# Deferred-norm cold start for the FFN (normalised copy parked in KT), split parameter load, and position-tiled matmuls at the end of the program

A Trainium2 kernel in raw Bass for eight cores, reviewed for correctness before it was run.

## The reference

~~~python
import jax, jax.numpy as jnp
from jax import lax
import numpy as np
D_MODEL = 1024
BATCH = 16
SEQ = 2048
DEPTH = 1
D_FF = 2816
N_HEADS = 8
QK_NOPE_DIM = 64
QK_ROPE_DIM = 32
QK_HEAD_DIM = QK_NOPE_DIM + QK_ROPE_DIM
V_HEAD_DIM = 64
Q_LORA_RANK = 384
KV_LORA_RANK = 256
CONV_DIM = 1024
CONV_WIDTH = 3
ROPE_THETA = 10000.0
Q_BLOCK = 128
NORM_EPS = 1e-6
ATTN_OUT_DIM = N_HEADS * V_HEAD_DIM
N_BRANCHES = 2
IN_SIZES = (Q_LORA_RANK, KV_LORA_RANK, QK_ROPE_DIM, CONV_DIM, CONV_DIM, CONV_DIM, D_MODEL, D_MODEL)
IN_DIM = sum(IN_SIZES)
IN_SPLITS = tuple(int(s) for s in np.cumsum(IN_SIZES)[:-1])
kernel_name = "hybrid_mla_shortconv_macaron_block"
def rmsnorm(x, gain):
    x32 = x.astype(jnp.float32)
    y = x32 * lax.rsqrt(jnp.mean(x32 * x32, axis=-1, keepdims=True) + NORM_EPS)
    return (y * gain.astype(jnp.float32)).astype(x.dtype)
def swiglu(h, w_gate, w_up, w_down):
    return (jax.nn.silu(h @ w_gate) * (h @ w_up)) @ w_down
def rope(t, positions):
    half = QK_ROPE_DIM // 2
    inv_freq = 1.0 / (ROPE_THETA ** (jnp.arange(half, dtype=jnp.float32) / half))
    ang = positions.astype(jnp.float32)[..., None] * inv_freq
    ang = ang.reshape(ang.shape[:2] + (1,) * (t.ndim - 3) + (half,))
    cos, sin = jnp.cos(ang).astype(t.dtype), jnp.sin(ang).astype(t.dtype)
    t1, t2 = t[..., :half], t[..., half:]
    return jnp.concatenate([t1 * cos - t2 * sin, t1 * sin + t2 * cos], axis=-1)
def causal_block_attention(q, k, v):
    b, s, h, dq = q.shape
    nb = s // Q_BLOCK
    scale = QK_HEAD_DIM ** -0.5
    q_blocks = q.reshape(b, nb, Q_BLOCK, h, dq).transpose(1, 0, 2, 3, 4)
    key_pos = jnp.arange(s)
    def one_block(args):
        qb, blk = args
        scores = jnp.einsum('bqhd,bkhd->bhqk', qb, k).astype(jnp.float32) * scale
        q_pos = blk * Q_BLOCK + jnp.arange(Q_BLOCK)
        mask = key_pos[None, :] <= q_pos[:, None]
        scores = jnp.where(mask[None, None], scores, -1e30)
        p = jax.nn.softmax(scores, axis=-1).astype(v.dtype)
        return jnp.einsum('bhqk,bkhd->bqhd', p, v)
    out = lax.map(one_block, (q_blocks, jnp.arange(nb)))
    return out.transpose(1, 0, 2, 3, 4).reshape(b, s, h * V_HEAD_DIM)
def setup_inputs(seed: int = 0) -> dict:
    key = jax.random.key(seed)
    ks = jax.random.split(key, 32)
    def w(k, shape, fan_in):
        return jax.random.normal(k, shape, jnp.float32) * fan_in ** -0.5
    def gain(k, n):
        return 1.0 + 0.02 * jax.random.normal(k, (n,), jnp.float32)
    positions = jnp.broadcast_to(jnp.arange(SEQ, dtype=jnp.int32)[None, :], (BATCH, SEQ))
    return {
        "x": jax.random.normal(ks[0], (BATCH, SEQ, D_MODEL), jnp.float32),
        "positions": positions,
        "ffn1_norm": gain(ks[1], D_MODEL),
        "ffn1_w_gate": w(ks[2], (D_MODEL, D_FF), D_MODEL),
        "ffn1_w_up": w(ks[3], (D_MODEL, D_FF), D_MODEL),
        "ffn1_w_down": w(ks[4], (D_FF, D_MODEL), D_FF),
        "mix_norm": gain(ks[5], D_MODEL),
        "w_in": w(ks[6], (D_MODEL, IN_DIM), D_MODEL),
        "gate_bias": 0.01 * jax.random.normal(ks[7], (N_BRANCHES * D_MODEL,), jnp.float32),
        "q_a_norm": gain(ks[8], Q_LORA_RANK),
        "w_uq": w(ks[9], (Q_LORA_RANK, N_HEADS * QK_HEAD_DIM), Q_LORA_RANK),
        "kv_a_norm": gain(ks[10], KV_LORA_RANK),
        "w_uk": w(ks[11], (KV_LORA_RANK, N_HEADS * QK_NOPE_DIM), KV_LORA_RANK),
        "w_uv": w(ks[12], (KV_LORA_RANK, N_HEADS * V_HEAD_DIM), KV_LORA_RANK),
        "q_head_norm": gain(ks[13], QK_HEAD_DIM),
        "k_head_norm": gain(ks[14], QK_HEAD_DIM),
        "w_proj_attn": w(ks[15], (ATTN_OUT_DIM, D_MODEL), ATTN_OUT_DIM),
        "conv_w": w(ks[16], (CONV_WIDTH, CONV_DIM), CONV_WIDTH),
        "w_proj_conv": w(ks[17], (CONV_DIM, D_MODEL), CONV_DIM),
        "w_out": w(ks[18], (D_MODEL, D_MODEL), D_MODEL),
        "ffn2_norm": gain(ks[19], D_MODEL),
        "ffn2_w_gate": w(ks[20], (D_MODEL, D_FF), D_MODEL),
        "ffn2_w_up": w(ks[21], (D_MODEL, D_FF), D_MODEL),
        "ffn2_w_down": w(ks[22], (D_FF, D_MODEL), D_FF),
    }
def reference(x, positions, ffn1_norm, ffn1_w_gate, ffn1_w_up, ffn1_w_down,
              mix_norm, w_in, gate_bias, q_a_norm, w_uq, kv_a_norm, w_uk, w_uv,
              q_head_norm, k_head_norm, w_proj_attn, conv_w, w_proj_conv, w_out,
              ffn2_norm, ffn2_w_gate, ffn2_w_up, ffn2_w_down):
    b, s, _ = x.shape
    for _layer in range(DEPTH):
        x = x + 0.5 * swiglu(rmsnorm(x, ffn1_norm), ffn1_w_gate, ffn1_w_up, ffn1_w_down)
        h = rmsnorm(x, mix_norm)
        proj = h @ w_in
        q_lat, kv_lat, k_rope_raw, xc, gB, gC, gate_logits = jnp.split(proj, IN_SPLITS, axis=-1)[:7] + []  if False else jnp.split(proj, IN_SPLITS, axis=-1)[:7]
        gate_logits = proj[..., IN_SPLITS[-1]:] if False else jnp.concatenate([gate_logits, proj[..., IN_SPLITS[-1]:]], axis=-1)
        q = (rmsnorm(q_lat, q_a_norm) @ w_uq).reshape(b, s, N_HEADS, QK_HEAD_DIM)
        c_kv = rmsnorm(kv_lat, kv_a_norm)
        k_nope = (c_kv @ w_uk).reshape(b, s, N_HEADS, QK_NOPE_DIM)
        v = (c_kv @ w_uv).reshape(b, s, N_HEADS, V_HEAD_DIM)
        k_rope = jnp.broadcast_to(k_rope_raw[:, :, None, :], (b, s, N_HEADS, QK_ROPE_DIM))
        k = jnp.concatenate([k_nope, k_rope], axis=-1)
        q = rmsnorm(q, q_head_norm)
        k = rmsnorm(k, k_head_norm)
        q = jnp.concatenate([q[..., :QK_NOPE_DIM], rope(q[..., QK_NOPE_DIM:], positions)], axis=-1)
        k = jnp.concatenate([k[..., :QK_NOPE_DIM], rope(k[..., QK_NOPE_DIM:], positions)], axis=-1)
        y_a = causal_block_attention(q, k, v) @ w_proj_attn
        u = gC * xc
        up = jnp.pad(u, ((0, 0), (CONV_WIDTH - 1, 0), (0, 0)))
        z = conv_w[0] * up[:, :s] + conv_w[1] * up[:, 1:s + 1] + conv_w[2] * up[:, 2:s + 2]
        y_b = (gB * z) @ w_proj_conv
        gates = jax.nn.sigmoid(gate_logits + gate_bias)
        merged = gates[..., :D_MODEL] * y_a + gates[..., D_MODEL:] * y_b
        x = x + merged @ w_out
        x = x + 0.5 * swiglu(rmsnorm(x, ffn2_norm), ffn2_w_gate, ffn2_w_up, ffn2_w_down)
    return x
~~~

## The kernel before

This version passed the check below.

Parts that the change does not touch are left out, as marked.

~~~python
import math
import numpy as np
import concourse.bass as bass
import concourse.mybir as mybir
from concourse.bass_utils import run_bass_kernel_spmd
F32 = mybir.dt.float32
BF16 = mybir.dt.bfloat16
I32 = mybir.dt.int32
AF = mybir.ActivationFunctionType
ALU = mybir.AluOpType
AX = mybir.AxisListType
NCORES = 8
S = 2048
D = 1024
DFF = 2816
NH = 8
DQK = 96
QL = 384
KVL = 256
TOK = 4096
G = 512
TPG = G // 128
NG = TOK // G
GPS = S // G
NTILE = TOK // 128
NFC = DFF // 128
EPS = 1e-6
NSLOT = 4
SLOTF = 5632
SM_SHIFT = math.sqrt(96.0)
KR = [(0, 4), (4, 11), (11, 22)]
NDELAY = 2
P_G1, P_GM, P_G2 = 0, 8, 16
P_GQ, P_GKV = 24, 27
P_GQH, P_GKH = 29, 125
P_GB = 221
P_CW = 237
P_INVF = 261
P_ID = 277
P_TRI = 405
P_GQC = 533
P_GKC = 534
NPAR = 535
class Dep:
    __slots__ = ("name", "w", "r", "excl")
    def __init__(self, name="", excl=False):
        self.name = name
        self.w = {}
# ... lines 49 to 57 left out
class FW:
# ... lines 59 to 68 left out
    def new_sem(self, name):
        self.sems[name] = self.nc.alloc_semaphore(name)
        return name
    def new_dma_sem(self, name):
        k = self.new_sem("d_" + name)
        self.dma_vals[k] = 0
# ... lines 75 to 99 left out
    def _emit_waits(self, eng, deps):
        for semk, val in deps.items():
            if eng.known.get(semk, 0) >= val:
                continue
            for e2 in self.E.values():
                if e2.sem == semk:
                    assert val <= e2.count, f"wait on unsignaled event {semk} {val}>{e2.count}"
            eng.known[semk] = val
            h = self.sems[semk]
            eng.ops.append(lambda e, h=h, val=val: e.wait_ge(h, val))
            self.nwaits += 1
    @staticmethod
    def _flat(lst):
# ... lines 113 to 118 left out
        return out
    def op(self, engname, fn, reads=(), writes=(), signal=True):
        eng = self.E[engname]
        reads = self._flat(reads)
# ... lines 123 to 125 left out
        if signal:
            eng.count += 1
            val = eng.count
            h = self.sems[eng.sem]
            eng.ops.append(lambda e, fn=fn, h=h: fn(e).then_inc(h, 1))
        else:
            val = eng.count + 1
# ... lines 133 to 141 left out
        return ev
    def dma(self, issuer, semk, fns, reads=(), writes=()):
        eng = self.E[issuer]
        reads = self._flat(reads)
# ... lines 146 to 148 left out
        for fn in fns:
            self.dma_vals[semk] += 16
            eng.ops.append(lambda e, fn=fn, h=h: fn(e).then_inc(h, 16))
        ev = (self.dma_vals[semk], "dma:" + semk)
        for d in writes:
# ... lines 154 to 159 left out
        return ev
    def wait(self, engname, reads):
        eng = self.E[engname]
        self._emit_waits(eng, self._collect(eng, self._flat(reads), ()))
    def final_wait(self, engname, semks):
        eng = self.E[engname]
        for semk in semks:
            h = self.sems[semk]
            v = self.dma_vals[semk]
            if v > 0:
                eng.ops.append(lambda e, h=h, v=v: e.wait_ge(h, v))
    def replay(self):
        with self.nc.Block() as block:
# ... lines 173 to 192 left out
FFN_GU = 2 * 8 * 128
FFN_D = NFC * 128
RING = 14336
UQKV = 3 * 768 + 2 * 1024
NWS = 16
# ... lines 198 to 223 left out
def pack_weights(inp):
    f32 = np.float32
    def kt(w):
        K, N = w.shape
# ... lines 228 to 263 left out
def pack_params(inp):
# ... lines 265 to 272 left out
    par[:, P_GKV:P_GKV + 2] = col(inp["kv_a_norm"], 2)
    par[:, P_GQH:P_GQH + 96] = np.asarray(inp["q_head_norm"], f32)[None, :]
    par[:, P_GKH:P_GKH + 96] = np.asarray(inp["k_head_norm"], f32)[None, :]
    par[:, P_GB:P_GB + 16] = col(inp["gate_bias"], 16)
    cw = np.asarray(inp["conv_w"], f32)
    par[:, P_CW:P_CW + 24] = cw.reshape(3, 8, 128).transpose(2, 1, 0).reshape(128, 24)
    half = 16
    invf = (1.0 / (10000.0 ** (np.arange(half, dtype=np.float32) / np.float32(half)))).astype(f32)
    par[:, P_INVF:P_INVF + 16] = invf[None, :]
    par[:, P_ID:P_ID + 128] = np.eye(128, dtype=f32)
    par[:, P_TRI:P_TRI + 128] = np.triu(np.ones((128, 128), f32))
# ... lines 284 to 286 left out
    par[0:64, P_GKC] = np.asarray(inp["k_head_norm"], f32)[0:64]
    return par
def build_program(ng=NG, order=None):
    recording = order is None
    order = [] if recording else order
    nc = bass.Bass("TRN2", target_bir_lowering=False)
    sizes = piece_sizes()
    offs = {}
    o = 0
    for n, F in sizes.items():
        offs[n] = o
        o += F
    WTOT = o
    x_d = nc.dram_tensor("x", [NG, 128, 8, G], F32, kind="ExternalInput").ap()
    pos_d = nc.dram_tensor("pos", [128, NTILE], I32, kind="ExternalInput").ap()
    par_d = nc.dram_tensor("par", [128, NPAR], F32, kind="ExternalInput").ap()
    ws_d = nc.dram_tensor("ws", [128, WTOT], F32, kind="ExternalInput").ap()
    out_d = nc.dram_tensor("out", [NG, 128, 8, G], F32, kind="ExternalOutput").ap()
    fw = FW(nc)
    sb = nc.alloc_sbuf_tensor
    op = fw.op
    par = sb("par_sb", [128, NPAR], F32)
    d_par = Dep("par")
    pos_t = sb("pos_sb", [128, NTILE], I32)
    d_pos = Dep("pos")
    identb = sb("identb", [128, 128], BF16)
    d_id = Dep("id")
    trib = sb("trib", [128, 128], BF16)
    d_tri = Dep("tri")
    sinT = sb("sinT", [128, NTILE, 16], F32)
    cosT = sb("cosT", [128, NTILE, 16], F32)
    d_sin, d_cos = Dep("sin"), Dep("cos")
    negM = sb("negM", [128, 1], F32)
    d_negM = Dep("negM")
    epsT = sb("epsT", [128, 1], F32)
    d_epsT = Dep("epsT")
    onesD = sb("onesD", [128, 128], F32)
    d_ones = Dep("ones")
    onec = sb("onec", [128, 1], F32)
    d_onec = Dep("onec")
    xres = [sb(f"xres{i}", [128, 8, G], F32) for i in range(2)]
    d_x = [[Dep(f"x{i}_{c}") for c in range(8)] for i in range(2)]
    hTb = [sb(f"hT{i}", [128, 8, G], BF16) for i in range(2)]
    d_hTb = [[Dep(f"hT{i}_{c}") for c in range(8)] for i in range(2)]
    actT = sb("actT", [128, NFC, G], BF16)
    d_act = [Dep(f"act{c}") for c in range(NFC)]
    KT = sb("KT", [128, NH, S], BF16)
    d_KT = [Dep(f"KT{t}") for t in range(S // 128)]
    Vc = sb("Vc", [128, S // 128, NH, 65], BF16)
    d_V = [Dep(f"V{t}") for t in range(S // 128)]
    QT = sb("QT", [128, NH, G], BF16)
# ... lines 338 to 382 left out
    d_ssh, d_rh, d_rhl = Dep("ssh"), Dep("rh"), Dep("rhl")
    def act_view(c0, nch, dtype, n):
        ap = actT[:, c0:c0 + nch, :].rearrange("p a b -> p (a b)")
        if dtype == F32:
# ... lines 387 to 389 left out
    SQ = conv_f[:, 0:3072].bitcast(F32).rearrange("p (h d) -> p h d", h=16)
# ... lines 391 to 433 left out
    d_posf = Dep("posf")
    pools = {}
    banks = [nc.alloc_psum_tensor(f"bank{i}", [128, 512], F32) for i in range(8)]
    d_bank = [Dep(f"bank{i}", excl=True) for i in range(8)]
    ALLB = tuple(range(8))
    def psum(pool=ALLB):
        i = pools.get(pool, 0)
        pools[pool] = i + 1
        i = pool[i % len(pool)]
        return banks[i], d_bank[i]
    def bview(bank):
        return bank[:].bitcast(BF16).rearrange("p (a b) -> p a b", a=8)
    s_set = fw.new_dma_sem("set")
    s_uq = fw.new_dma_sem("uq")
    s_xin = [[fw.new_dma_sem(f"xin{i}_{c}") for c in range(8)] for i in range(2)]
    s_xout = [[fw.new_dma_sem(f"xout{i}_{c}") for c in range(8)] for i in range(2)]
    ws = {"next": 0, "use": 0, "head": 0, "live": [], "old": [], "held": []}
    wdep = {}
    def w_fill():
        while ws["next"] < len(order):
            i = ws["next"]
            F = sizes[order[i]]
            off = ws["head"]
            if off + F > RING:
                off = 0
            for (a, b, j) in ws["live"]:
                if a < off + F and off < b:
                    return
            if i >= NWS and any(j <= i - NWS for (_, _, j) in ws["live"]):
                return
            kill = [e for e in ws["old"] if e[0] < off + F and off < e[1]]
            ws["old"] = [e for e in ws["old"] if not (e[0] < off + F and off < e[1])]
            extra = [wdep[j] for (_, _, j) in kill]
            if i >= NWS:
                extra.append(wdep[i - NWS])
            d = Dep(f"wp{i}")
            wdep[i] = d
            wo_ = offs[order[i]]
            fw.dma("pool", s_w[i % NWS],
                   [lambda e, off=off, wo_=wo_, F=F: e.dma_start(out=ring[:, off:off + F], in_=ws_d[:, wo_:wo_ + F])],
                   writes=[d] + extra)
            ws["live"].append((off, off + F, i))
            ws["next"] += 1
            ws["head"] = off + F
    def w_release(i):
        for e in ws["live"]:
            if e[2] == i:
                ws["live"].remove(e)
                ws["old"].append(e)
                return
    def w_get(name, keep=()):
        if recording:
            order.append(name)
            return ring[:, 0:sizes[name]], Dep("none")
        i = ws["use"]
        ws["use"] += 1
        assert order[i] == name, (order[i], name)
        for (hn, hi) in list(ws["held"]):
            if hn not in keep:
                w_release(hi)
                ws["held"].remove((hn, hi))
        w_fill()
        assert i in wdep, ("weight piece not issued", name)
        ws["held"].append((name, i))
        off = [e[0] for e in ws["live"] if e[2] == i][0]
        return ring[:, off:off + sizes[name]], wdep[i]
    def rsqrt_small(dst, d_dst, src, d_src, n, mul):
        ra = n_ra[:, 0:n]
        op("act", lambda e: e.activation(out=ra, in_=src, func=AF.Ln, scale=mul, bias=epsT[:]),
           reads=[d_src, d_epsT], writes=[d_nra])
        op("act", lambda e: e.activation(out=dst, in_=ra, func=AF.Exp, scale=-0.5), reads=[d_nra], writes=[d_dst])
    def norm_stat(xb, c, ai=0, direct=False):
        acc, d_acc = accs[ai], d_accs[ai]
        if c == 0:
            op("act", lambda e: e.activation(out=acc[:], in_=xres[xb][:, 0, :], func=AF.Square),
               reads=[d_x[xb][0]], writes=[d_acc])
            return
        b = c % 2
        op("act", lambda e: e.activation(out=sqb[b][:], in_=xres[xb][:, c, :], func=AF.Square),
           reads=[d_x[xb][c]], writes=[d_sq[b]])
        if direct and c == 7:
            return
        op("dve", lambda e: e.tensor_tensor(out=acc[:], in0=acc[:], in1=sqb[b][:], op=ALU.add),
           reads=[d_acc, d_sq[b]], writes=[d_acc])
    def ln_table():
        op("act", lambda e: e.activation(out=n_ra[:, 0:1], in_=epsT[:], func=AF.Ln), reads=[d_epsT], writes=[d_nra])
    def norm_finish(pool, ai=0, direct=False):
        acc, d_acc = accs[ai], d_accs[ai]
        pb, dpb = psum(pool)
        if direct:
            op("pe", lambda e: e.matmul(pb[:], lhsT=onesD[:], rhs=acc[:], start=True, stop=False),
               reads=[d_ones, d_acc], writes=[dpb], signal=False)
            op("pe", lambda e: e.matmul(pb[:], lhsT=onesD[:], rhs=sqb[1][:], start=False, stop=True),
               reads=[d_ones, d_sq[1]], writes=[dpb])
        else:
            for i in range(3):
                op("pe", lambda e, i=i: e.matmul(pb[:], lhsT=onesB[:], rhs=acc3[i][:], start=(i == 0), stop=(i == 2)),
                   reads=[d_onesB, d_acc3[i]], writes=[dpb], signal=(i == 2))
        op("act", lambda e: e.activation(out=rbc[:], in_=pb[:], func=AF.Ln, bias=epsT[:]),
           reads=[dpb, d_epsT], writes=[d_rbc])
        op("act", lambda e: e.activation(out=rbc[:], in_=rbc[:], func=AF.Exp, scale=-0.5),
           reads=[d_rbc], writes=[d_rbc])
    def norm_split(ai=0):
        acc, d_acc = accs[ai], d_accs[ai]
        op("dve", lambda e: e.tensor_copy(out=acc3[0][:], in_=acc[:]), reads=[d_acc], writes=[d_acc3[0]])
        op("dve", lambda e: e.tensor_tensor(out=acc[:], in0=acc[:], in1=acc3[0][:], op=ALU.subtract),
           reads=[d_acc, d_acc3[0]], writes=[d_acc])
        op("dve", lambda e: e.tensor_copy(out=acc3[1][:], in_=acc[:]), reads=[d_acc], writes=[d_acc3[1]])
        op("dve", lambda e: e.tensor_tensor(out=acc3[2][:], in0=acc[:], in1=acc3[1][:], op=ALU.subtract),
           reads=[d_acc, d_acc3[1]], writes=[d_acc3[2]])
    def norm_apply(xb, hb, gcol, c):
        op("dve", lambda e: e.scalar_tensor_tensor(out=hTb[hb][:, c, :], in0=xres[xb][:, c, :],
                                                    scalar=par[:, gcol + c:gcol + c + 1], in1=rbc[:],
                                                    op0=ALU.mult, op1=ALU.mult),
           reads=[d_x[xb][c], d_rbc, d_par], writes=[d_hTb[hb][c]])
    FB, AB = (0, 1, 2, 3), (4, 5, 6, 7)
    def norm_all(xb, hb, gcol, stats):
        ln_table()
        if stats:
            for c in range(8):
                norm_stat(xb, c, 0, True)
        norm_finish(AB, direct=True)
        for c in range(8):
            norm_apply(xb, hb, gcol, c)
    def ffn(xb, hb, f, sched, stats_after=False, tail_store=None, cold=False):
        hT, d_hT = hTb[hb], d_hTb[hb]
        def gu_mm(parts, ks):
            for k in ks:
                for (a_, wv, dw, pb, dpb) in parts:
                    op("pe", lambda e, k=k, a_=a_, wv=wv, pb=pb: e.matmul(pb[:], lhsT=wv[:, a_, k, :], rhs=hT[:, k, :],
                                                                          start=(k == 0), stop=(k == 7)),
                       reads=[dw, d_hT[k]], writes=[dpb], signal=(k == 7))
        def gu_ev(c, bg, dbg, bu, dbu):
            b = c % 2
            op("act", lambda e: e.activation(out=sg[b][:], in_=bg[:], func=AF.Silu), reads=[dbg], writes=[d_sg[b]])
            op("dve", lambda e: e.tensor_tensor(out=actT[:, c, :], in0=sg[b][:], in1=bu[:], op=ALU.mult),
               reads=[d_sg[b], dbu], writes=[d_act[c]])
            for t in sched.get(c, ()):
                t()
        def parts_of(c, keep=()):
            wt, dw = w_get(f"{f}gu{c}", keep=keep)
            wv = wt.rearrange("p (a k m) -> p a k m", a=2, k=8)
            return [(a_, wv, dw) + psum(FB) for a_ in range(2)]
        c0 = 0
        if cold:
            ps = [parts_of(0), parts_of(1, keep=(f"{f}gu0",))]
            gu_mm(ps[0] + ps[1], range(8))
            for c in range(2):
                gu_ev(c, *(ps[c][0][3:] + ps[c][1][3:]))
            c0 = 2
        for c in range(c0, NFC):
            p = parts_of(c)
            gu_mm(p[0:1], range(8))
            gu_mm(p[1:2], range(8))
            gu_ev(c, *(p[0][3:] + p[1][3:]))
        for c in range(8):
            wt, dw = w_get(f"{f}d{c}")
            wv = wt.rearrange("p (k m) -> p k m", k=NFC)
            ab, dab = psum(FB)
            for kc in range(NFC):
                op("pe", lambda e, kc=kc, wv=wv, ab=ab: e.matmul(ab[:], lhsT=wv[:, kc, :], rhs=actT[:, kc, :],
                                                                 start=(kc == 0), stop=(kc == NFC - 1)),
                   reads=[dw, d_act[kc]], writes=[dab], signal=(kc == NFC - 1))
            op("dve", lambda e, c=c, ab=ab: e.scalar_tensor_tensor(
                out=xres[xb][:, c, :], in0=ab[:], scalar=0.5, in1=xres[xb][:, c, :], op0=ALU.mult, op1=ALU.add),
               reads=[dab, d_x[xb][c]], writes=[d_x[xb][c]])
            if stats_after:
                norm_stat(xb, c, 1)
            if tail_store is not None:
                tail_store(c)
            for t in sched.get(NFC + c, ()):
                t()
    def latents(hb, g):
        gi = g % GPS
        tile0 = g * TPG
        hT, d_hT = hTb[hb], d_hTb[hb]
        ST = {}
        def lat_pe(j):
            wt, dw = w_get(f"lat{j}")
            wv = wt.rearrange("p (k m) -> p k m", k=8)
            pl, dpl = psum((4, 5))
            for k in range(8):
                op("pe", lambda e, k=k: e.matmul(pl[:], lhsT=wv[:, k, :], rhs=hT[:, k, :], start=(k == 0), stop=(k == 7)),
                   reads=[dw, d_hT[k]], writes=[dpl], signal=(k == 7))
            ai = 0 if j < 3 else 1
            first = j in (0, 3)
            b = j % 2
            dst, d_dst = (accs[ai], d_accs[ai]) if first else (sqb[b], d_sq[b])
            op("act", lambda e: e.activation(out=dst[:], in_=pl[:], func=AF.Square,
                                              scale=math.sqrt(float(KVL) / QL) if j < 3 else 1.0),
               reads=[dpl], writes=[d_dst])
            op("act", lambda e: e.activation(out=lt5[:, j, :], in_=pl[:], func=AF.Copy, scale=par[:, P_GQ + j:P_GQ + j + 1]),
               reads=[dpl, d_par], writes=[d_lt5[j]])
            if not first:
                op("dve", lambda e: e.tensor_tensor(out=accs[ai][:], in0=accs[ai][:], in1=sqb[b][:], op=ALU.add),
                   reads=[d_accs[ai], d_sq[b]], writes=[d_accs[ai]])
        def lat_stat():
            ps, dps = psum((6,))
            ST["ss"] = (ps, dps)
            for n in range(8):
                ai, tt = n // 4, n % 4
                op("pe", lambda e, n=n, ai=ai, tt=tt: e.matmul(ps[:, n:n + 1], lhsT=accs[ai][:, tt * 128:(tt + 1) * 128],
                                                               rhs=onec[:], start=(n == 0), stop=(n == 7), skip_group_check=True),
                   reads=[d_accs[ai], d_onec], writes=[dps], signal=(n == 7))
        def kr_pe():
            wt, dw = w_get("kr")
            wv = wt.rearrange("p (k m) -> p k m", k=8)
            pl, dpl = psum((7,))
            for tt in range(TPG):
                for k in range(8):
# ... lines 644 to 714 left out
        def t_k(tt):
            pk, dpk, pq0, dpq0, pq1, dpq1 = ST.pop(tt)
            for (pq, dpq, o) in ((pq0, dpq0, 0), (pq1, dpq1, 4)):
                pv_ = pq[:, 0:384].rearrange("p (h d) -> p h d", h=4)
                op("dve", lambda e, pv_=pv_, o=o: e.tensor_tensor(out=qf[:, o:o + 4, 0:64], in0=pv_[:, :, 0:64],
                                                                  in1=rhl[:, o:o + 4, None].broadcast_to([128, 4, 64]),
                                                                  op=ALU.mult), reads=[dpq, d_rhl], writes=[d_qf])
            op("dve", lambda e: e.tensor_tensor(out=kf[:, :, 0:64], in0=pk[:].rearrange("p (h d) -> p h d", h=NH),
                                                 in1=rhl[:, 8:16, None].broadcast_to([128, NH, 64]), op=ALU.mult),
               reads=[dpk, d_rhl], writes=[d_kf])
            op("dve", lambda e: e.tensor_tensor(out=kf[:, :, 64:96], in0=kbr[:, tt, None, :].broadcast_to([128, NH, 32]),
                                                 in1=rh[:, 8:16, None].broadcast_to([128, NH, 32]), op=ALU.mult),
               reads=[d_kbr, d_rh], writes=[d_kf])
        def t_tr(tt):
            st = gi * TPG + tt
            tsl = slice(tt * 128, (tt + 1) * 128)
            tq, d_tq = psum(AB)
            tk, d_tk = psum(AB)
            tqv, tkv = bview(tq), bview(tk)
            for h in range(NH):
                op("pe", lambda e, h=h: e.transpose(out=tqv[0:96, h, :], in_=qf[:, h, :], identity=identb[:]),
                   reads=[d_qf, d_id], writes=[d_tq], signal=(h == NH - 1))
            for h in range(NH):
                op("pe", lambda e, h=h: e.transpose(out=tkv[0:96, h, :], in_=kf[:, h, :], identity=identb[:]),
                   reads=[d_kf, d_id], writes=[d_tk], signal=(h == NH - 1))
            op("dve", lambda e: e.tensor_scalar(out=QT[0:96, :, tsl], in0=tqv[0:96, :, :],
                                                 scalar1=par[0:96, P_GQC:P_GQC + 1], scalar2=None, op0=ALU.mult),
               reads=[d_tq, d_par], writes=[d_QT[tt]])
            op("dve", lambda e: e.tensor_scalar(out=KT[0:96, :, st * 128:(st + 1) * 128], in0=tkv[0:96, :, :],
                                                 scalar1=par[0:96, P_GKC:P_GKC + 1], scalar2=None, op0=ALU.mult),
               reads=[d_tk, d_par], writes=[d_KT[st]])
        return lat_pe, lat_stat, kr_pe, lat_fin, t_mm, t_stat, t_q, t_k, t_tr
    def latent_sched(xb, hb, g):
        lat_pe, lat_stat, kr_pe, lat_fin, t_mm, t_stat, t_q, t_k, t_tr = latents(hb, g)
        L = lambda f, *a: (lambda: f(*a))
        sc = {0: [L(norm_split, 1)],
              1: [L(norm_finish, (4, 5), 1)],
              2: [L(norm_apply, xb, hb, P_GM, c) for c in range(5)],
              3: [L(norm_apply, xb, hb, P_GM, c) for c in range(5, 8)],
              4: [L(lat_pe, 0), L(lat_pe, 1)],
              5: [L(lat_pe, 2), L(lat_pe, 3)],
              6: [L(lat_pe, 4), L(kr_pe)],
              7: [lat_stat],
              8: [L(lat_fin)]}
        for tt in range(TPG):
            s0 = 9 + 5 * tt
            for i, f in ((0, t_mm), (1, t_stat), (2, t_q), (3, t_k)):
                sc.setdefault(s0 + i, []).append(L(f, tt))
            sc.setdefault(s0 + 5, []).append(L(t_tr, tt))
        return sc
    def rope(dst1, dst2, t1, t2, cosb, sinb, tmp, d_tmp, reads, writes, eng="dve"):
        a, b_, c_, d_ = tmp
        da, db, dc, dd = d_tmp
        op(eng, lambda e: e.tensor_tensor(out=a, in0=t1, in1=cosb, op=ALU.mult), reads=reads, writes=[da])
        op(eng, lambda e: e.tensor_tensor(out=b_, in0=t2, in1=sinb, op=ALU.mult), reads=reads, writes=[db])
        op(eng, lambda e: e.tensor_tensor(out=c_, in0=t1, in1=sinb, op=ALU.mult), reads=reads, writes=[dc])
        op(eng, lambda e: e.tensor_tensor(out=d_, in0=t2, in1=cosb, op=ALU.mult), reads=reads, writes=[dd])
        op(eng, lambda e: e.tensor_tensor(out=dst1, in0=a, in1=b_, op=ALU.subtract), reads=[da, db], writes=writes)
        op(eng, lambda e: e.tensor_tensor(out=dst2, in0=c_, in1=d_, op=ALU.add), reads=[dc, dd], writes=writes)
    SB_, OB_, CB_ = (0, 1, 2), (3, 4), (5, 6, 7)
    def mixer(xb, hb, g, side_m4):
        gi = g % GPS
        hT, d_hT = hTb[hb], d_hTb[hb]
        CV = {}
        dq = []
        def conv_unit(u):
            c, i_ = u // 3, u % 3
            b = c % 2
            if i_ == 0:
                wt, dw = w_get(f"conv{c}")
                CV[c] = (wt.rearrange("p (k i m) -> p k i m", k=8, i=3), dw)
            wv, dw = CV[c]
            if i_ == 1:
                while dq:
                    dq.pop(0)()
            pb_, dpb_ = psum(CB_)
# ... lines 791 to 839 left out
        LOOK = 3
# ... lines 841 to 885 left out
        for c in range(8):
# ... lines 887 to 917 left out
            op("dve", lambda e, b=b, pyb=pyb: e.tensor_tensor(out=m2[b][:], in0=pyb[:], in1=sbb[b][:], op=ALU.mult),
               reads=[dpyb, d_sbb[b]], writes=[d_m2[b]])
            op("dve", lambda e, b=b, pya=pya: e.tensor_tensor(out=m1[b][:], in0=pya[:], in1=sa[b][:], op=ALU.mult),
               reads=[dpya, d_sa[b]], writes=[d_m1[b]])
            op("dve", lambda e, b=b, c=c: e.tensor_tensor(out=mrgT[:, c, :], in0=m1[b][:], in1=m2[b][:], op=ALU.add),
               reads=[d_m1[b], d_m2[b]], writes=[d_mrg[c]] + (d_QT if c == 0 else []))
            for t in side_m4.get(c, ()):
                t()
        def wo_mm(c, ks, wv, dw, po, dpo):
            for k in ks:
                op("pe", lambda e, k=k: e.matmul(po[:], lhsT=wv[:, k, :], rhs=mrgT[:, k, :], start=(k == 0), stop=(k == 7)),
                   reads=[dw, d_mrg[k]] + (d_QT if c == 7 and k == 7 else []), writes=[dpo], signal=(k == 7))
        def wo_ev(c, po, dpo):
            op("dve", lambda e: e.tensor_tensor(out=xres[xb][:, c, :], in0=po[:], in1=xres[xb][:, c, :], op=ALU.add),
               reads=[dpo, d_x[xb][c]], writes=[d_x[xb][c]])
            for t in side_m4.get(8 + c, ()):
                t()
        first = []
        for c in range(3):
            wt, dw = w_get(f"wo{c}", keep=("wo0", "wo1"))
            first.append((c, wt.rearrange("p (k m) -> p k m", k=8), dw) + psum())
        for (c, wv, dw, po, dpo) in first:
            wo_mm(c, range(7), wv, dw, po, dpo)
        for (c, wv, dw, po, dpo) in first:
            wo_mm(c, (7,), wv, dw, po, dpo)
            wo_ev(c, po, dpo)
        for c in range(3, 8):
            wt, dw = w_get(f"wo{c}")
            wv = wt.rearrange("p (k m) -> p k m", k=8)
            po, dpo = psum()
            wo_mm(c, range(8), wv, dw, po, dpo)
            wo_ev(c, po, dpo)
        pools[FB] = 1
    def load_x(g, c):
        xb = g % 2
        fw.dma("sp", s_xin[xb][c], [lambda e: e.dma_start(out=xres[xb][:, c, :], in_=x_d[g, :, c, :])], writes=[d_x[xb][c]])
    def store_x(g, c):
        xb = g % 2
        fw.dma("sp", s_xout[xb][c], [lambda e: e.dma_start(out=out_d[g, :, c, :], in_=xres[xb][:, c, :])], reads=[d_x[xb][c]])
    for c in range(8):
        load_x(0, c)
    fw.dma("sp", s_set, [lambda e: e.dma_start(out=par[:], in_=par_d[:, :]),
                         lambda e: e.dma_start(out=pos_t[:], in_=pos_d[:, :])], writes=[d_par, d_pos])
    op("dve", lambda e: e.memset(hTb[1][:, 0, :], 0.0), writes=[d_hTb[1][0]])
    op("dve", lambda e: e.memset(epsT[:], EPS), writes=[d_epsT])
    op("dve", lambda e: e.memset(onesD[:], 1.0 / D), writes=[d_ones])
    op("dve", lambda e: e.memset(onesB[:], 1.0 / D), writes=[d_onesB])
    op("dve", lambda e: e.memset(onec[:], 1.0), writes=[d_onec])
    for i in range(30):
        op("pe", lambda e: e.matmul(banks[7][:], lhsT=hTb[1][:, 0, 0:128], rhs=hTb[1][:, 0, :], start=True, stop=True),
           reads=[d_hTb[1][0]], writes=[d_bank[7]])
    fw.wait("pool", [d_x[0][5]])
    if not recording:
        w_fill()
    op("pool", lambda e: e.memset(Vc[:], 1.0), writes=d_V)
    norm_all(0, 0, P_G1, True)
    op("dve", lambda e: e.tensor_copy(out=identb[:], in_=par[:, P_ID:P_ID + 128]), reads=[d_par], writes=[d_id])
    op("dve", lambda e: e.tensor_copy(out=trib[:], in_=par[:, P_TRI:P_TRI + 128]), reads=[d_par], writes=[d_tri])
    op("dve", lambda e: e.memset(negM[:], -SM_SHIFT), writes=[d_negM])
    op("dve", lambda e: e.tensor_copy(out=posf[:], in_=pos_t[:]), reads=[d_pos], writes=[d_posf])
    TWO_PI = 2.0 * math.pi
    C1 = 6.28125
    C2 = TWO_PI - C1
    def angles():
        op("dve", lambda e: e.tensor_tensor(out=tA[:], in0=posf[:, :, None].broadcast_to([128, NTILE, 16]),
                                             in1=par[:, None, P_INVF:P_INVF + 16].broadcast_to([128, NTILE, 16]), op=ALU.mult),
           reads=[d_posf, d_par], writes=d_tA)
    def reduce_angle(shift):
        op("dve", lambda e: e.tensor_scalar(out=tB[:], in0=tA[:], scalar1=shift, scalar2=None, op0=ALU.add),
           reads=d_tA, writes=d_tB)
        op("dve", lambda e: e.tensor_scalar(out=tI[:], in0=tB[:], scalar1=1.0 / TWO_PI, scalar2=None, op0=ALU.mult),
           reads=d_tB, writes=d_tI)
        op("dve", lambda e: e.tensor_copy(out=tC[:], in_=tI[:]), reads=d_tI, writes=d_tC)
        op("dve", lambda e: e.scalar_tensor_tensor(out=tB[:], in0=tC[:], scalar=-C1, in1=tB[:], op0=ALU.mult, op1=ALU.add),
           reads=[d_tC, d_tB], writes=d_tB)
        op("dve", lambda e: e.scalar_tensor_tensor(out=tB[:], in0=tC[:], scalar=-C2, in1=tB[:], op0=ALU.mult, op1=ALU.add),
           reads=[d_tC, d_tB], writes=d_tB)
        op("dve", lambda e: e.tensor_scalar(out=tB[:], in0=tB[:], scalar1=-3.1415925, scalar2=3.1415925, op0=ALU.max, op1=ALU.min),
           reads=d_tB, writes=d_tB)
    def sine(dst, d_dst):
        op("act", lambda e: e.activation(out=dst[:], in_=tB[:], func=AF.Sin), reads=d_tB, writes=[d_dst])
    def load_uqkv():
        fw.dma("pool", s_uq, [lambda e: e.dma_start(out=uqkv[:], in_=ws_d[:, offs["uqkv"]:offs["uqkv"] + UQKV])],
               writes=[d_uqkv])
    def merged(*ds):
        out = {}
        for d in ds:
            for k, v in d.items():
                out.setdefault(k, []).extend(v)
        return out
    L = lambda f, *a: (lambda: f(*a))
    stages = stage_order(ng)
    hb_of = {st: i % 2 for i, st in enumerate(stages)}
    def plain_norm(xb, hb, gcol, stats):
        sc = {}
        n = 0
        if stats:
            for c in range(8):
                sc[c // 2] = sc.get(c // 2, []) + [L(norm_stat, xb, c)]
            n = 4
        sc[n] = sc.get(n, []) + [norm_split]
        sc[n + 1] = [L(norm_finish, AB)]
        for c in range(8):
            sc[n + 2 + c // 2] = sc.get(n + 2 + c // 2, []) + [L(norm_apply, xb, hb, gcol, c)]
        return sc
    for i, (kind, g) in enumerate(stages):
        xb = g % 2
        hb = hb_of[(kind, g)]
        nk, ng_ = stages[i + 1] if i + 1 < len(stages) else (None, None)
        if nk is not None:
            nhb = hb_of[(nk, ng_)]
        if kind == "mx":
            if nk == "f1":
                sm_ = plain_norm(ng_ % 2, nhb, P_G1, True)
            else:
                sm_ = {8 + c: [L(norm_stat, xb, c, 0, True)] for c in range(8)}
            mixer(xb, hb, g, sm_)
            if nk == "f2":
                norm_all(xb, nhb, P_G2, False)
            continue
        if nk == "mx" and kind == "f1" and ng_ == g:
            sched = {}
        elif nk == "mx":
            sched = latent_sched(ng_ % 2, nhb, ng_)
        elif nk == "f2":
            sched = plain_norm(ng_ % 2, nhb, P_G2, True)
        elif nk == "f1":
            sched = plain_norm(ng_ % 2, nhb, P_G1, True)
        else:
            sched = {}
        cold = i == 0 or (kind == "f2" and stages[i - 1] == ("mx", g))
        if i == 0:
            if ng > 1:
                nsched = {10 + n: t for n, t in sched.items()}
                for c in range(8):
                    def lx(c=c):
                        fw.wait("sp", [d_act[1 + c]])
                        load_x(1, c)
                    nsched[1 + c] = nsched.get(1 + c, []) + [lx]
                sched = nsched
            for n, t in ((2, angles), (3, L(reduce_angle, 0.0)), (5, L(sine, sinT, d_sin)),
                         (6, L(reduce_angle, 0.5 * math.pi)), (8, L(sine, cosT, d_cos)), (12, load_uqkv)):
                sched[n] = sched.get(n, []) + [t]
        if kind == "f1":
            ffn(xb, hb, "f1", sched, stats_after=True, cold=cold)
        else:
            def tail(c, g=g):
                store_x(g, c)
                if c == 7 and g + 2 < ng:
                    for c_ in range(8):
                        load_x(g + 2, c_)
            ffn(xb, hb, "f2", sched, tail_store=tail, cold=cold)
    if recording:
        return order
    fw.final_wait("sp", [s for l in s_xout for s in l])
    assert ws["use"] == len(order)
    fw.replay()
    return nc, WTOT, fw
_CACHE = {}
def kernel(**inputs):
    x = np.asarray(inputs["x"], np.float32)
    positions = np.asarray(inputs["positions"], np.int32)
    if "nc" not in _CACHE:
        _CACHE["nc"] = build_program(order=build_program())
    nc, WTOT, fw = _CACHE["nc"]
    ws = pack_weights(inputs)
    assert ws.shape == (128, WTOT), (ws.shape, WTOT)
    par = pack_params(inputs)
    in_maps = []
    for c in range(NCORES):
        xc = x[2 * c:2 * c + 2].reshape(NG, G, 8, 128).transpose(0, 3, 2, 1)
        pc = np.ascontiguousarray(positions[2 * c:2 * c + 2].reshape(NTILE, 128).T)
        in_maps.append({"x": np.ascontiguousarray(xc), "pos": pc, "par": par, "ws": ws})
    res = run_bass_kernel_spmd(nc, in_maps, core_ids=list(range(NCORES)))
    out = np.stack([np.asarray(r["out"], np.float32).transpose(0, 3, 2, 1).reshape(2, S, D) for r in res.results], axis=0)
    return out.reshape(16, S, D)
~~~

## The change

An FFN stage with no earlier stage to hide its RMS norm should not leave the PE idle while the norm is computed. The first four gate/up chunks therefore run on `x * gain` in bf16, and `scaled_ev` multiplies their PSUM results by the per-token `rbc`. Meanwhile the properly normalised activations are written into an idle quarter of `KT`, and the remaining chunks read them from there. The gain columns get their own early DMA, the first weight piece is issued at once, and a short series of row- and column-tiled matmuls is issued on the PE after the last stage.

~~~diff
--- before.py
+++ after.py
@@ -305,9 +305,10 @@
     fw = FW(nc)
     sb = nc.alloc_sbuf_tensor
     op = fw.op
     par = sb("par_sb", [128, NPAR], F32)
-    d_par = Dep("par")
+    d_parg = Dep("parg")
+    d_par = [Dep("par"), d_parg]
     pos_t = sb("pos_sb", [128, NTILE], I32)
     d_pos = Dep("pos")
     identb = sb("identb", [128, 128], BF16)
     d_id = Dep("id")
@@ -448,10 +449,10 @@
     s_xin = [[fw.new_dma_sem(f"xin{i}_{c}") for c in range(8)] for i in range(2)]
     s_xout = [[fw.new_dma_sem(f"xout{i}_{c}") for c in range(8)] for i in range(2)]
     ws = {"next": 0, "use": 0, "head": 0, "live": [], "old": [], "held": []}
     wdep = {}
-    def w_fill():
-        while ws["next"] < len(order):
+    def w_fill(limit=None):
+        while ws["next"] < (len(order) if limit is None else limit):
             i = ws["next"]
             F = sizes[order[i]]
             off = ws["head"]
             if off + F > RING:
@@ -501,91 +502,120 @@
         ra = n_ra[:, 0:n]
         op("act", lambda e: e.activation(out=ra, in_=src, func=AF.Ln, scale=mul, bias=epsT[:]),
            reads=[d_src, d_epsT], writes=[d_nra])
         op("act", lambda e: e.activation(out=dst, in_=ra, func=AF.Exp, scale=-0.5), reads=[d_nra], writes=[d_dst])
-    def norm_stat(xb, c, ai=0, direct=False):
+    def norm_sq(xb, c, ai=0):
+        dst, d_dst = (accs[ai], d_accs[ai]) if c == 0 else (sqb[c % 2], d_sq[c % 2])
+        op("act", lambda e: e.activation(out=dst[:], in_=xres[xb][:, c, :], func=AF.Square),
+           reads=[d_x[xb][c]], writes=[d_dst])
+    def norm_add(c, ai=0):
         acc, d_acc = accs[ai], d_accs[ai]
-        if c == 0:
-            op("act", lambda e: e.activation(out=acc[:], in_=xres[xb][:, 0, :], func=AF.Square),
-               reads=[d_x[xb][0]], writes=[d_acc])
-            return
         b = c % 2
-        op("act", lambda e: e.activation(out=sqb[b][:], in_=xres[xb][:, c, :], func=AF.Square),
-           reads=[d_x[xb][c]], writes=[d_sq[b]])
-        if direct and c == 7:
-            return
         op("dve", lambda e: e.tensor_tensor(out=acc[:], in0=acc[:], in1=sqb[b][:], op=ALU.add),
            reads=[d_acc, d_sq[b]], writes=[d_acc])
+    def norm_stat(xb, c, ai=0):
+        norm_sq(xb, c, ai)
+        if c > 0:
+            norm_add(c, ai)
+    def gain_only(xb, hb, gcol, c, eng, d_g):
+        g_ = par[:, gcol + c:gcol + c + 1]
+        if eng == "act":
+            op("act", lambda e: e.activation(out=hTb[hb][:, c, :], in_=xres[xb][:, c, :], func=AF.Copy, scale=g_),
+               reads=[d_x[xb][c], d_g], writes=[d_hTb[hb][c]])
+        else:
+            op("dve", lambda e: e.tensor_scalar(out=hTb[hb][:, c, :], in0=xres[xb][:, c, :], scalar1=g_, scalar2=None, op0=ALU.mult),
+               reads=[d_x[xb][c], d_g], writes=[d_hTb[hb][c]])
     def ln_table():
         op("act", lambda e: e.activation(out=n_ra[:, 0:1], in_=epsT[:], func=AF.Ln), reads=[d_epsT], writes=[d_nra])
-    def norm_finish(pool, ai=0, direct=False):
-        acc, d_acc = accs[ai], d_accs[ai]
-        pb, dpb = psum(pool)
-        if direct:
-            op("pe", lambda e: e.matmul(pb[:], lhsT=onesD[:], rhs=acc[:], start=True, stop=False),
-               reads=[d_ones, d_acc], writes=[dpb], signal=False)
-            op("pe", lambda e: e.matmul(pb[:], lhsT=onesD[:], rhs=sqb[1][:], start=False, stop=True),
-               reads=[d_ones, d_sq[1]], writes=[dpb])
-        else:
-            for i in range(3):
-                op("pe", lambda e, i=i: e.matmul(pb[:], lhsT=onesB[:], rhs=acc3[i][:], start=(i == 0), stop=(i == 2)),
-                   reads=[d_onesB, d_acc3[i]], writes=[dpb], signal=(i == 2))
+    def rms_of(pb, dpb):
         op("act", lambda e: e.activation(out=rbc[:], in_=pb[:], func=AF.Ln, bias=epsT[:]),
            reads=[dpb, d_epsT], writes=[d_rbc])
         op("act", lambda e: e.activation(out=rbc[:], in_=rbc[:], func=AF.Exp, scale=-0.5),
            reads=[d_rbc], writes=[d_rbc])
+    def norm_direct(pb, dpb):
+        op("pe", lambda e: e.matmul(pb[:], lhsT=onesD[:], rhs=accs[0][:], start=True, stop=False),
+           reads=[d_ones, d_accs[0]], writes=[dpb], signal=False)
+        op("pe", lambda e: e.matmul(pb[:], lhsT=onesD[:], rhs=sqb[1][:], start=False, stop=True),
+           reads=[d_ones, d_sq[1]], writes=[dpb])
+        rms_of(pb, dpb)
+    def norm_finish(pool):
+        pb, dpb = psum(pool)
+        for i in range(3):
+            op("pe", lambda e, i=i: e.matmul(pb[:], lhsT=onesB[:], rhs=acc3[i][:], start=(i == 0), stop=(i == 2)),
+               reads=[d_onesB, d_acc3[i]], writes=[dpb], signal=(i == 2))
+        rms_of(pb, dpb)
     def norm_split(ai=0):
         acc, d_acc = accs[ai], d_accs[ai]
         op("dve", lambda e: e.tensor_copy(out=acc3[0][:], in_=acc[:]), reads=[d_acc], writes=[d_acc3[0]])
         op("dve", lambda e: e.tensor_tensor(out=acc[:], in0=acc[:], in1=acc3[0][:], op=ALU.subtract),
            reads=[d_acc, d_acc3[0]], writes=[d_acc])
         op("dve", lambda e: e.tensor_copy(out=acc3[1][:], in_=acc[:]), reads=[d_acc], writes=[d_acc3[1]])
         op("dve", lambda e: e.tensor_tensor(out=acc3[2][:], in0=acc[:], in1=acc3[1][:], op=ALU.subtract),
            reads=[d_acc, d_acc3[1]], writes=[d_acc3[2]])
+    hN = KT[:, :, S // 2:S // 2 + G]
+    d_hN = [Dep(f"hN{c}") for c in range(8)]
+    d_KTn = d_KT[8:12]
     def norm_apply(xb, hb, gcol, c):
-        op("dve", lambda e: e.scalar_tensor_tensor(out=hTb[hb][:, c, :], in0=xres[xb][:, c, :],
+        dst, d_dst = (hN, [d_hN[c]] + (d_KTn if c == 0 else [])) if hb is None else (hTb[hb], [d_hTb[hb][c]])
+        op("dve", lambda e: e.scalar_tensor_tensor(out=dst[:, c, :], in0=xres[xb][:, c, :],
                                                     scalar=par[:, gcol + c:gcol + c + 1], in1=rbc[:],
                                                     op0=ALU.mult, op1=ALU.mult),
-           reads=[d_x[xb][c], d_rbc, d_par], writes=[d_hTb[hb][c]])
+           reads=[d_x[xb][c], d_rbc, d_par], writes=d_dst)
     FB, AB = (0, 1, 2, 3), (4, 5, 6, 7)
-    def norm_all(xb, hb, gcol, stats):
-        ln_table()
-        if stats:
-            for c in range(8):
-                norm_stat(xb, c, 0, True)
-        norm_finish(AB, direct=True)
-        for c in range(8):
-            norm_apply(xb, hb, gcol, c)
-    def ffn(xb, hb, f, sched, stats_after=False, tail_store=None, cold=False):
+    def ffn(xb, hb, f, sched, stats_after=False, tail_store=None, cold=None):
         hT, d_hT = hTb[hb], d_hTb[hb]
-        def gu_mm(parts, ks):
+        def gu_mm(parts, ks, h_, d_h, last=()):
             for k in ks:
                 for (a_, wv, dw, pb, dpb) in parts:
-                    op("pe", lambda e, k=k, a_=a_, wv=wv, pb=pb: e.matmul(pb[:], lhsT=wv[:, a_, k, :], rhs=hT[:, k, :],
+                    op("pe", lambda e, k=k, a_=a_, wv=wv, pb=pb: e.matmul(pb[:], lhsT=wv[:, a_, k, :], rhs=h_[:, k, :],
                                                                           start=(k == 0), stop=(k == 7)),
-                       reads=[dw, d_hT[k]], writes=[dpb], signal=(k == 7))
+                       reads=[dw, d_h[k], last if k == 7 else ()], writes=[dpb], signal=(k == 7))
         def gu_ev(c, bg, dbg, bu, dbu):
             b = c % 2
             op("act", lambda e: e.activation(out=sg[b][:], in_=bg[:], func=AF.Silu), reads=[dbg], writes=[d_sg[b]])
             op("dve", lambda e: e.tensor_tensor(out=actT[:, c, :], in0=sg[b][:], in1=bu[:], op=ALU.mult),
                reads=[d_sg[b], dbu], writes=[d_act[c]])
             for t in sched.get(c, ()):
                 t()
-        def parts_of(c, keep=()):
+        def scaled_ev(c, bg, dbg, bu, dbu):
+            b = c % 2
+            op("dve", lambda e: e.tensor_tensor(out=sg[b][:], in0=bg[:], in1=rbc[:], op=ALU.mult),
+               reads=[dbg, d_rbc], writes=[d_sg[b]])
+            op("act", lambda e: e.activation(out=sg[b][:], in_=sg[b][:], func=AF.Silu), reads=[d_sg[b]], writes=[d_sg[b]])
+            op("dve", lambda e: e.tensor_tensor(out=sqb[b][:], in0=bu[:], in1=rbc[:], op=ALU.mult),
+               reads=[dbu, d_rbc], writes=[d_sq[b]])
+            op("dve", lambda e: e.tensor_tensor(out=actT[:, c, :], in0=sg[b][:], in1=sqb[b][:], op=ALU.mult),
+               reads=[d_sg[b], d_sq[b]], writes=[d_act[c]])
+        def parts_of(c, bks=None, keep=()):
             wt, dw = w_get(f"{f}gu{c}", keep=keep)
             wv = wt.rearrange("p (a k m) -> p a k m", a=2, k=8)
-            return [(a_, wv, dw) + psum(FB) for a_ in range(2)]
+            return [(a_, wv, dw) + (psum(FB) if bks is None else (banks[bks[a_]], d_bank[bks[a_]])) for a_ in range(2)]
         c0 = 0
-        if cold:
-            ps = [parts_of(0), parts_of(1, keep=(f"{f}gu0",))]
-            gu_mm(ps[0] + ps[1], range(8))
-            for c in range(2):
-                gu_ev(c, *(ps[c][0][3:] + ps[c][1][3:]))
-            c0 = 2
+        if cold is not None:
+            gcol, ksplit = cold
+            ps = [parts_of(0, (1, 2)), parts_of(1, (3, 4), keep=(f"{f}gu0",))]
+            gu_mm(ps[0] + ps[1], range(ksplit), hT, d_hT)
+            norm_direct(banks[7], d_bank[7])
+            gu_mm(ps[0] + ps[1], range(ksplit, 8), hT, d_hT)
+            for c, bks in ((2, (5, 6)), (3, (0, 7))):
+                ps.append(parts_of(c, bks))
+                gu_mm(ps[c][0:1], range(8), hT, d_hT)
+                gu_mm(ps[c][1:2], range(8), hT, d_hT)
+            scaled_ev(0, *(ps[0][0][3:] + ps[0][1][3:]))
+            for c in range(8):
+                norm_apply(xb, None, gcol, c)
+            for c in range(1, 4):
+                scaled_ev(c, *(ps[c][0][3:] + ps[c][1][3:]))
+            for c in range(4):
+                for t in sched.get(c, ()):
+                    t()
+            hT, d_hT = hN, d_hN
+            pools[FB] = 1
+            c0 = 4
         for c in range(c0, NFC):
             p = parts_of(c)
-            gu_mm(p[0:1], range(8))
-            gu_mm(p[1:2], range(8))
+            gu_mm(p[0:1], range(8), hT, d_hT)
+            gu_mm(p[1:2], range(8), hT, d_hT, d_KTn if cold is not None and c == NFC - 1 else ())
             gu_ev(c, *(p[0][3:] + p[1][3:]))
         for c in range(8):
             wt, dw = w_get(f"{f}d{c}")
             wv = wt.rearrange("p (k m) -> p k m", k=NFC)
@@ -602,8 +632,12 @@
             if tail_store is not None:
                 tail_store(c)
             for t in sched.get(NFC + c, ()):
                 t()
+        for n in sorted(sched):
+            if n >= NFC + 8:
+                for t in sched[n]:
+                    t()
     def latents(hb, g):
         gi = g % GPS
         tile0 = g * TPG
         hT, d_hT = hTb[hb], d_hTb[hb]
@@ -747,9 +781,9 @@
     def latent_sched(xb, hb, g):
         lat_pe, lat_stat, kr_pe, lat_fin, t_mm, t_stat, t_q, t_k, t_tr = latents(hb, g)
         L = lambda f, *a: (lambda: f(*a))
         sc = {0: [L(norm_split, 1)],
-              1: [L(norm_finish, (4, 5), 1)],
+              1: [L(norm_finish, (4, 5))],
               2: [L(norm_apply, xb, hb, P_GM, c) for c in range(5)],
               3: [L(norm_apply, xb, hb, P_GM, c) for c in range(5, 8)],
               4: [L(lat_pe, 0), L(lat_pe, 1)],
               5: [L(lat_pe, 2), L(lat_pe, 3)],
@@ -953,25 +987,34 @@
         fw.dma("sp", s_xin[xb][c], [lambda e: e.dma_start(out=xres[xb][:, c, :], in_=x_d[g, :, c, :])], writes=[d_x[xb][c]])
     def store_x(g, c):
         xb = g % 2
         fw.dma("sp", s_xout[xb][c], [lambda e: e.dma_start(out=out_d[g, :, c, :], in_=xres[xb][:, c, :])], reads=[d_x[xb][c]])
-    for c in range(8):
+    s_parg = fw.new_dma_sem("parg")
+    load_x(0, 0)
+    fw.dma("sp", s_parg, [lambda e: e.dma_start(out=par[:, 0:P_GQH], in_=par_d[:, 0:P_GQH])], writes=[d_parg])
+    for c in range(1, 8):
         load_x(0, c)
-    fw.dma("sp", s_set, [lambda e: e.dma_start(out=par[:], in_=par_d[:, :]),
-                         lambda e: e.dma_start(out=pos_t[:], in_=pos_d[:, :])], writes=[d_par, d_pos])
+    fw.dma("sp", s_set, [lambda e: e.dma_start(out=par[:, P_GQH:NPAR], in_=par_d[:, P_GQH:NPAR]),
+                         lambda e: e.dma_start(out=pos_t[:], in_=pos_d[:, :])], writes=[d_par[0], d_pos])
     op("dve", lambda e: e.memset(hTb[1][:, 0, :], 0.0), writes=[d_hTb[1][0]])
     op("dve", lambda e: e.memset(epsT[:], EPS), writes=[d_epsT])
     op("dve", lambda e: e.memset(onesD[:], 1.0 / D), writes=[d_ones])
     op("dve", lambda e: e.memset(onesB[:], 1.0 / D), writes=[d_onesB])
     op("dve", lambda e: e.memset(onec[:], 1.0), writes=[d_onec])
-    for i in range(30):
+    for i in range(12):
         op("pe", lambda e: e.matmul(banks[7][:], lhsT=hTb[1][:, 0, 0:128], rhs=hTb[1][:, 0, :], start=True, stop=True),
            reads=[d_hTb[1][0]], writes=[d_bank[7]])
-    fw.wait("pool", [d_x[0][5]])
     if not recording:
+        w_fill(1)
+        fw.wait("pool", [d_x[0][4]])
         w_fill()
     op("pool", lambda e: e.memset(Vc[:], 1.0), writes=d_V)
-    norm_all(0, 0, P_G1, True)
+    ln_table()
+    for c in range(8):
+        gain_only(0, 0, P_G1, c, "dve" if c % 2 else "act", d_parg)
+        norm_sq(0, c)
+        if 1 < c:
+            norm_add(c - 1)
     op("dve", lambda e: e.tensor_copy(out=identb[:], in_=par[:, P_ID:P_ID + 128]), reads=[d_par], writes=[d_id])
     op("dve", lambda e: e.tensor_copy(out=trib[:], in_=par[:, P_TRI:P_TRI + 128]), reads=[d_par], writes=[d_tri])
     op("dve", lambda e: e.memset(negM[:], -SM_SHIFT), writes=[d_negM])
     op("dve", lambda e: e.tensor_copy(out=posf[:], in_=pos_t[:]), reads=[d_pos], writes=[d_posf])
@@ -1029,12 +1072,15 @@
         if kind == "mx":
             if nk == "f1":
                 sm_ = plain_norm(ng_ % 2, nhb, P_G1, True)
             else:
-                sm_ = {8 + c: [L(norm_stat, xb, c, 0, True)] for c in range(8)}
+                sm_ = {}
+                for c in range(8):
+                    sm_[8 + c] = [L(gain_only, xb, nhb, P_G2, c, "act", d_par), L(norm_sq, xb, c)]
+                    if c > 1:
+                        sm_[8 + c].append(L(norm_add, c - 1))
+                sm_[15].append(ln_table)
             mixer(xb, hb, g, sm_)
-            if nk == "f2":
-                norm_all(xb, nhb, P_G2, False)
             continue
         if nk == "mx" and kind == "f1" and ng_ == g:
             sched = {}
         elif nk == "mx":
@@ -1044,9 +1090,11 @@
         elif nk == "f1":
             sched = plain_norm(ng_ % 2, nhb, P_G1, True)
         else:
             sched = {}
-        cold = i == 0 or (kind == "f2" and stages[i - 1] == ("mx", g))
+        cold = (P_G1, 8) if i == 0 else (P_G2, 4) if kind == "f2" and stages[i - 1] == ("mx", g) else None
+        if kind == "f2" and cold:
+            sched = {n + 2: t for n, t in sched.items()}
         if i == 0:
             if ng > 1:
                 nsched = {10 + n: t for n, t in sched.items()}
                 for c in range(8):
@@ -1066,8 +1114,22 @@
                 if c == 7 and g + 2 < ng:
                     for c_ in range(8):
                         load_x(g + 2, c_)
             ffn(xb, hb, "f2", sched, tail_store=tail, cold=cold)
+    hz, d_hz = hTb[0], d_hTb[0]
+    for i in range(2):
+        for j in range(4):
+            op("pe", lambda e, j=j: e.matmul(banks[4][32 * j:32 * j + 32, :], lhsT=hz[:, 1, 32 * j:32 * j + 32], rhs=hz[:, j, :],
+                                             start=True, stop=True, tile_position=(0, 32 * j)), reads=[d_hz], writes=[d_bank[4]])
+    for i in range(2):
+        for j in range(2):
+            op("pe", lambda e, j=j: e.matmul(banks[5][64 * j:64 * j + 64, :], lhsT=hz[:, 1, 64 * j:64 * j + 64], rhs=hz[:, j, :],
+                                             start=True, stop=True, tile_position=(0, 64 * j)), reads=[d_hz], writes=[d_bank[5]])
+    for bks, rows in (((4, 5), ((0, 64), (64, 64))), ((6, 4, 5), ((0, 64), (64, 32), (96, 32))), ((7, 6, 7), ((0, 64), (64, 32), (96, 32)))):
+        for bk, (r0, nr) in zip(bks, rows):
+            op("pe", lambda e, bk=bk, r0=r0, nr=nr: e.matmul(banks[bk][:], lhsT=hz[r0:r0 + nr, 1, 0:128], rhs=hz[r0:r0 + nr, 2, :],
+                                                             start=True, stop=True, tile_position=(r0, 0)),
+               reads=[d_hz], writes=[d_bank[bk]])
     if recording:
         return order
     fw.final_wait("sp", [s for l in s_xout for s in l])
     assert ws["use"] == len(order)
~~~

## The check

The check is the build for the chip, then a run in the instruction-level simulator with its race detector on. The run must end, and the outputs must be finite and agree with the reference within bounds. The ways it can end:

A. it passes
B. a data race: two accesses to the same memory (SBUF, PSUM or DRAM) that nothing orders, a PSUM bank conflict among them
C. a semaphore race: a wait that different increments can meet, or an increment or clear that is not ordered with a wait and can change what the wait sees
D. deadlock or hang: instructions wait on each other for ever, whether the build finds the cycle, the simulator stops, or the run times out
E. NaN or inf turns up in an output or on the way
F. wrong values: finite, but they differ from the reference by more than the check allows
G. a read of memory that was never written or still holds another tile's data, or an access out of bounds
H. the build refuses the kernel: no space, an operand or instruction that the hardware rules do not allow, or a check of the builder such as low-precision accumulation
I. the chip stops the program with an error

## The review, before the run

**KT as scratch.** `hN = KT[:, :, S // 2:S // 2 + G]` covers columns 1024–1535, which are tiles 8–11, matching `d_KTn = d_KT[8:12]`.
- `stage_order` is not shown. The two x buffers and the branches imply f1(0), f1(1), mx(0), f2(0), mx(1), f1(2), f2(1), …, mx(7), f2(7).
- The cold stages are then f1(0), f2(0) and f2(7). During f2(0), the latents of group 1 write tiles 4–7. Tiles 8–11 are first filled during f2(1). By f2(7), mx(7) has finished with KT.
- `norm_apply` with c == 0 writes `d_KTn`, so it waits for earlier KT readers. The other seven chunks follow on DVE.
- The last hN read, at chunk `NFC - 1` with k == 7, reads `d_KTn`, so a later `t_tr` write waits for it. Safe on that stage order.

**PSUM in the cold path.** Chunks 0–3 use banks (1,2), (3,4), (5,6), (0,7), and the statistic uses bank 7. The chunk-3 up matmul on bank 7 waits for the ACT `Ln` read in `rms_of`. That read depends only on earlier work, so there is no cycle. `pools[FB] = 1` only rotates the pool. Groups interleaved over k sit in different banks, so their start flags do not clear one another.

**Unsignalled events.** With ksplit = 4, the matmuls for k 0–3 record count+1, and the second matmul of `norm_direct` supplies that increment. No other engine is asked to wait before it is emitted.

**Statistics.** `norm_add(c - 1)` runs for c = 2..7, so `accs[0]` holds squares 0–6 and `sqb[1]` holds square 7. `norm_direct` adds exactly these two. `scaled_ev(1)` overwrites `sqb[1]` only after the PE read, through `d_sq[1]`. `accs[1]`, needed by `norm_split(1)` in f2(0), is untouched by the cold path. `rbc` is rewritten by `norm_finish` only after all four `scaled_ev` calls and all `norm_apply` calls.

**Schedule shift.** Latent slots reach 9 + 15 + 5 = 29, and +2 makes 31. The new loop over `n >= NFC + 8` runs that last `t_tr`.

**Weights.** `parts_of(2)` releases gu0 and gu1 only after all their matmuls are recorded. `w_fill(1)` keeps the piece order.

**Parameters.** Columns 0:29 and 29:535 are disjoint DMAs. `d_par` becomes a list and relies on `_flat`, whose body is hidden; nested lists such as `[d_tC, d_tB]` already passed through it. The empty tuple in `last if k == 7 else ()` needs tuples handled too.

**Numerics.** The gain is folded per row and `rbc` is per token column, so scaling after the matmul is algebraically the same. bf16 rounding is relative, so leaving x unnormalised costs little.

**Trailing matmuls, least trusted.** Their results are never read. `hz` is `hTb[0]`, fully written by then. Each column-tile output starts at the partition matching its tile position.
- PE-to-PE waits must be skipped by the framework, since accumulation chains with `signal=False` would trip its assert. Program order is therefore all that separates these writes.
- Row tiles (0,64) and (64,64) use banks 4 and 5. The next set uses 6, 4, 5.
- The last set uses 7, 6, 7, so rows 0–63 and rows 96–127 both write bank 7 with no wait between them.
- The Trainium skill's PSUM page says different row tiles of one tiling mode writing one bank and quadrant collide. Here one is a 64-row tile and the other a 32-row tile, so the measured case does not match exactly. Within each tile size, neighbouring matmuls use different banks.
- Whether the detector orders these two by PE program order is the open question. The (96, 0) position is the other one; the skill's TensorE page lists 96 as a legal start.

The cold path closes on the code shown and the inferred stage order. The residual doubt is bank 7 at the tail.

A 0.58, B 0.20, C 0.01, D 0.03, E 0.01, F 0.04, G 0.02, H 0.10, I 0.01
Forecast: A.

## The result

The version passed the check. It also gave the right result on a Trainium2 chip.

## Why

The run shows that the version passes the check and gives the right result on a chip. The reasons below come from reading the code. The variants named as slips were not run.

**Running sum of squares.** Square 0 goes straight to `accs[0]`; two `sqb` buffers serve the other seven, and each add now lags one trip behind its square. At trip c, `norm_sq` overwrites `sqb[c % 2]`, which held square c-2. The add of c-2 was emitted at trip c-1 by `norm_add(c - 1)`, so `d_sq` orders the overwrite behind it. `accs[0]` ends with squares 0 to 6, and `norm_direct` adds square 7 from `sqb[1]`. A lag of two trips, with the add still emitted after `norm_sq`, would have lost squares and given finite wrong values.

**Statistic in the middle of open sums.** With `ksplit` 4, chunks 0 and 1 are half summed in banks 1 to 4 when `norm_direct(banks[7], d_bank[7])` is issued. It starts its own sum in bank 7, which none of those groups uses. Had it been given one of banks 1 to 4, its `start=True` matmul would have overwritten a half-built sum.

**Bank 7 again.** Chunk 3's up product also goes to bank 7. In code order, `norm_direct` and its `Ln` read on ACT come first, and the chunk-3 matmuls follow. The PE therefore waits for an ACT instruction that needs nothing emitted after it, and no cycle closes.

**`rbc`.** `scaled_ev` and `norm_apply` read it in the cold block. In f2(0), the shift by 2 puts `norm_split` in slot 2 and `norm_finish` in slot 3. Both are emitted after all four `scaled_ev` calls, and `d_rbc` covers the rewrite.

**Shifted schedule.** The last transpose step sat in slot 9 + 15 + 5 = 29 and moves to 31. The down loop reaches only `NFC + 7`, which is 29. The new loop under `if n >= NFC + 8:` runs it. Without that loop, one K tile and one quarter of Q would not have been written for the group.

**KT as scratch.** `hN` covers columns 1024 to 1535, which are tiles 8 to 11. On the inferred stage order, the cold f2 of group 0 runs beside latents that write tiles 4 to 7, and the last cold stage comes after the last attention. The first `norm_apply` writes `d_KTn` and the last gate/up chunk reads it, so the K writers and readers on either side are ordered. A quarter that the next group's latents fill would have mixed K with activations.

**Deferred scaling.** `rbc` varies by token, which is the column of every product, and the gain varies by contraction row. Multiplying gate and up by `rbc` after the sum, and applying Silu after that, is the same formula apart from rounding. Applying Silu before the scale would not be. The result shows that the rounding stays within bounds.

**Tail matmuls.** All are PE instructions into banks 4 to 7, and no later instruction shown reads those banks. The row-tiled ones run in this order:

| Matmul | Rows | Bank |
|---|---|---|
| 1 | 0–63 | 4 |
| 2 | 64–127 | 5 |
| 3 | 0–63 | 6 |
| 4 | 64–95 | 4 |
| 5 | 96–127 | 5 |
| 6 | 0–63 | 7 |
| 7 | 64–95 | 6 |
| 8 | 96–127 | 7 |

Each tile height meets each bank once. The check raised nothing here, and the build accepted the tile positions, 96 included.

**Not settled.** The evidence does not show whether the detector counts PE program order as enough for these writes or simply does not look at this pair. The stage order and the dependency collection lie in lines left out. No run of the changed kernel leaves out just the tail or just the KT scratch.

## On a chip

The Trainium skill's PSUM page says that two TensorE writes from different row tiles of one tiling mode into one bank and quadrant collide on the chip, and a simulator pass does not by itself rule that out for the tail. The chip run gave the right result, but by the code no output depends on what the tail writes, so right values say nothing about what those banks held.

## The review in hindsight

The forecast was right. What decided it was closing the cold path with numbers: KT tiles 8–11 against tiles 4–7, squares 0–6 plus 7, and slot 31 caught by the new loop.

There is one real gap. The review says `accs[0]` holds squares 0 to 6, but it does not check that the two `sqb` buffers survive the one-trip lag. The add of square c-2 at trip c-1, before the overwrite at trip c, shows that they do.

In the tail it narrowed the doubt to "bank 7" without naming banks 4 and 6, which also take a 64-row tile and later a 32-row tile on other rows. Writing the eight matmuls out in order shows that bank 7 is the closest pair, with one matmul between. Bank 4 has two between and bank 6 has three, and in each of those gaps rows 0–63 are used again, which does not happen in the bank 7 gap. The 0.20 for a race rested partly on a measured case that, as the review itself noted, does not match these tile shapes exactly.

## What to carry to other kernels

When a schedule is shifted, compute the last slot and check that some loop still reaches it. When an add is moved a trip behind its producer, check that the buffer's next overwrite comes after that add. When a buffer is lent out as scratch, name the tiles and list who writes or reads them during the loan. For tiled matmuls, write out rows and bank per instruction in order, because different row tiles of one tiling mode must not write one PSUM bank and quadrant at the same time on the chip.
